# A change to a kernel

A Trainium2 kernel in raw Bass. Each change is traced through the code before it is run; then its result is given, and at the end why.

## The inputs

From the reference program:

~~~python
D_MODEL = 1024
BATCH = 1
SEQ = 512
DEPTH = 2
DEC_BATCH = 1
DEC_SEQ = 64
PAST_LEN = 1024
CHUNK = 64
N_A = DEPTH // 2
N_B = DEPTH - N_A
GROUP = 16
N_GROUPS = D_MODEL // GROUP
P_STATE = 64
HEAD_DIM = 64
V_DIM = 2 * HEAD_DIM
N_HEADS = D_MODEL // V_DIM
D_FF = ((8 * D_MODEL // 3 + 127) // 128) * 128
ROPE_THETA = 10000.0
Q_BLOCK = 128
ALPHA = (2 * DEPTH) ** 0.25
BETA = (8 * DEPTH) ** -0.25
LN_EPS = 1e-5
RMS_EPS = 1e-5
kernel_name = 'yoco_s5_diffattn_streaming_step'
~~~

The reference program's inputs, by name, type and shape:

~~~text
x_prompt: float32 [1, 512, 1024]
x_sample: float32 [1, 64, 1024]
cache_k: float32 [1, 1024, 8, 2, 64]
cache_v: float32 [1, 1024, 8, 128]
state_ssm_re: float32 [1, 1, 64, 64]
state_ssm_im: float32 [1, 1, 64, 64]
ln_g: float32 [2, 3, 1024]
ln_b: float32 [2, 3, 1024]
ffn_w_in: float32 [2, 2, 1024, 5632]
ffn_w_out: float32 [2, 2, 2816, 1024]
ssm_a_re: float32 [1, 64, 64]
ssm_a_im: float32 [1, 64, 64]
ssm_log_dt: float32 [1, 64]
ssm_b_re: float32 [1, 64, 64, 16]
ssm_b_im: float32 [1, 64, 64, 16]
ssm_c_re: float32 [1, 64, 16, 64]
ssm_c_im: float32 [1, 64, 16, 64]
ssm_d: float32 [1, 1024]
ssm_w_glu: float32 [1, 1024, 2048]
attn_w_q: float32 [1, 1024, 1024]
attn_w_kv: float32 [1024, 2048]
attn_lam: float32 [1, 4, 64]
attn_subln_g: float32 [1, 128]
attn_w_o: float32 [1, 1024, 1024]
~~~

## The kernel

This version passes the check below. Parts that the changes do not touch are left out, as marked.

~~~python
import math
from contextlib import ExitStack
import numpy as np
import concourse.bass as bass
from concourse import mybir
F32 = mybir.dt.float32
F32R = mybir.dt.float32r
I32 = mybir.dt.int32
ALU = mybir.AluOpType
ACT = mybir.ActivationFunctionType
AX = mybir.AxisListType
P = 128
D = 1024
DT = D // P
SEQ, DEC, PAST = 512, 64, 1024
T = SEQ + DEC
# ... lines 17 to 20 left out
HD, NH = 64, 8
# ... lines 22 to 26 left out
TT = [(i * P, min(P, T - i * P)) for i in range(5)]
# ... lines 28 to 30 left out
TILES_OF = ((0, 1), (2, 3, 4))
BLK = 4
GB = 16
NGRP = (NT[0] // (BLK * GB), NT[1] // (BLK * GB))
NBLK = (NT[0] // BLK, NT[1] // BLK)
LEVELS = 4
PARTS = (8, 7, 7)
KMAX = 8
RAWS, WS, PSS = 4, 3, 4
FIRST, ROWS = {}, []
def _stage(key, count, k):
    FIRST[key] = len(ROWS)
    ROWS.extend([k] * count)
def _ffn(f, h, parts=(0, 1, 2), held=False):
    for p in parts:
        _stage(("in", f, h, p), 2 * PARTS[p], DT)
        if not (held and p == parts[-1]):
            _stage(("out", f, h, p), DT, PARTS[p])
_ffn(0, 0)
# ... lines 50 to 63 stand in the diff
    _stage(("o", _h), DT, DT)
for _h in range(2):
    _ffn(3, _h)
N_TILES = len(ROWS)
HID = {}
for _f in range(4):
    for _h in range(2):
        for _p in range(len(PARTS)):
# ... lines 72 to 79 stand in the diff
TWO_PI_1 = 6.28125
TWO_PI_2 = float(np.float32(2 * math.pi - TWO_PI_1))
TWO_PI_3 = float(2 * math.pi - TWO_PI_1 - TWO_PI_2)
LN2_1 = 0.693359375
LN2_2 = math.log(2) - LN2_1
ROUND = 1.5 * 2.0 ** 23
LAM_INIT = 0.8 - 0.6 * math.exp(-0.3 * 1)
def wait(eng, sem, value):
    if value > 0:
        eng.wait_ge(sem, value)
def chained(*works):
    for work in works:
        yield from work
def together(*works):
# ... lines 94 to 116 left out
def finish(beside):
    if beside is not None:
        for _ in beside:
            pass
def build(nc, x_prompt, x_sample, cache_k, cache_v, state_re, state_im, ln_g, ln_b, w_in, w_out,
# ... lines 122 to 125 left out
    with ctx:
# ... lines 127 to 197 left out
        xtok += [gm(f"xtok{i}", [P, D]) for i in TILES_OF[1]]
# ... lines 199 to 217 left out
        vtok = km("vtok", [P, 5, D])
# ... lines 219 to 231 left out
        ov = [cm(f"ov{s}", [DEC, P]) for s in range(2)]
# ... lines 233 to 239 left out
        exS = [xa(f"exS{s}", [P, PAST + DEC]) for s in range(2)]
        kTc = [xa(f"kTc{s}", [P, PAST]) for s in range(2)]
        assert xa.at <= vt_at
        sqs = Map(kt_at)("sqs", [DEC, D])
# ... lines 244 to 246 left out
        kTs = Map(ln_end)("kTs", [P, NH, DEC])
        assert ln_end + 4 * NH * DEC <= h_at
# ... lines 249 to 253 left out
        ps = ctx.enter_context(nc.psum_tensor("tile_ps", [P, PSS, 512], F32))
# ... lines 255 to 262 left out
        tile_done = sem("tile_done")
        drained = [sem(f"drained{s}") for s in range(PSS)]
# ... lines 265 to 268 left out
        glu_z = sem("glu_z")
# ... lines 270 to 276 left out
        ln_sd = sem("ln_deviation")
# ... lines 278 to 293 left out
        kv_v = w_kv.rearrange("(k p) c -> p k c", p=P)
# ... lines 295 to 304 left out
        def sp_in(sp, f, h, p):
            n, f0 = FIRST["in", f, h, p], sum(PARTS[:p])
            for i in range(PARTS[p]):
                sp_tile(sp, n + 2 * i, w_in_v[f // 2, f % 2], (f0 + i) * P)
                sp_tile(sp, n + 2 * i + 1, w_in_v[f // 2, f % 2], (FT + f0 + i) * P)
        def sp_out(sp, f, h, p):
            n, f0 = FIRST["out", f, h, p], sum(PARTS[:p])
            for d in range(DT):
                sp_tile(sp, n + d, w_out_v[f // 2, f % 2][:, f0:f0 + PARTS[p]], d * P)
        def sp_ffn(sp, f, h, held=False):
            for p in range(len(PARTS)):
                sp_in(sp, f, h, p)
                if not (held and p == len(PARTS) - 1):
                    sp_out(sp, f, h, p)
        def sp_plain(sp, key, view, count, after=None):
            for i in range(count):
                sp_tile(sp, FIRST[key] + i, view, i * P)
                if after is not None and i == 6:
                    after(sp)
        def sp_glu(sp, h):
            for i in range(DT):
                n = FIRST["glu", h] + 2 * i
# ... lines 327 to 340 left out
        def act_drained(act, n):
            if n:
                act.wait_ge(drained[(n - 1) % PSS], (n - 1) // PSS + 1)
        def pe_tile(pe, n, h, hi, lo, ready=None, have=0):
            pe.wait_ge(w_lo, n + 1)
            wait(pe, drained[n % PSS], n // PSS)
            o, w = ps[:, n % PSS, 0:NT[h]], n % WS
# ... lines 348 to 355 left out
        def bank(n, h):
            return ps[:, n % PSS, 0:NT[h]]
        def pe_plain(pe, key, h, count, have, beside=None):
            for i in range(count):
                pe_tile(pe, FIRST[key] + i, h, xh[h], xl[h], None if i else x_ready[h], have)
                step(beside)
        def pe_in(pe, f, h, p, beside=None):
            for i in range(2 * PARTS[p]):
                pe_tile(pe, FIRST["in", f, h, p] + i, h, xh[h], xl[h], None if i or p else x_ready[h], X_OF_FFN[f])
                step(beside)
        def pe_out(pe, f, h, p, beside=None):
            for d in range(DT):
                pe_tile(pe, FIRST["out", f, h, p] + d, h, hh, hl, None if d else hl_ready, HID[f, h, p])
                step(beside)
        def act_in(act, f, h, p, beside=None):
            N = NT[h]
            for i in range(PARTS[p]):
                n = FIRST["in", f, h, p] + 2 * i
                act.wait_ge(tile_done, n + 1)
                act_drained(act, n)
                nc.scalar.activation(sil[:, 0:N], bank(n, h), ACT.Silu).then_inc(drained[n % PSS], 1)
# ... lines 377 to 379 left out
                act.wait_ge(drained[(n + 1) % PSS], (n + 1) // PSS + 1)
                nc.scalar.copy(hh[:, i, 0:N], hf[:, 0:N]).then_inc(hh_ready, 1)
                step(beside)
        def act_out(act, f, h, p, beside=None):
            act_prepare(act, ("out", f, h, p), DT, beside)
        def act_prepare(act, key, count, beside):
            for i in range(count):
                act_hi(act, FIRST[key] + i + WS)
                step(beside)
        def dve_in(dve, f, h, p, beside=None):
            N = NT[h]
            for i in range(PARTS[p]):
                n = FIRST["in", f, h, p] + 2 * i
# ... lines 393 to 395 left out
                dve.wait_ge(drained[n % PSS], n // PSS + 1)
                wait(dve, hl_ready, HID[f, h, p] + i)
                nc.vector.scalar_tensor_tensor(out=hf[:, 0:N], in0=sil[:, 0:N], scalar=0.5, in1=bank(n + 1, h),
                                               op0=ALU.mult, op1=ALU.mult).then_inc(drained[(n + 1) % PSS], 1)
                dve_lo(dve, n + 1 + WS)
                step(beside)
        def dve_out(dve, f, h, p, beside=None):
            dve_add(dve, ("out", f, h, p), h, 1.0 if p else ALPHA, beside)
        def dve_add(dve, key, h, alpha, beside=None):
            for d in range(DT):
                n = FIRST[key] + d
                dve.wait_ge(tile_done, n + 1)
                nc.vector.scalar_tensor_tensor(out=r[:, d, CS[h]], in0=r[:, d, CS[h]], scalar=alpha, in1=bank(n, h),
                                               op0=ALU.mult, op1=ALU.add).then_inc(drained[n % PSS], 1)
# ... lines 410 to 421 left out
        def pool_in(pool, f, h, p, beside=None):
            N = NT[h]
            for i in range(PARTS[p]):
# ... lines 425 to 431 left out
        def pool_out(pool, f, h, p, beside=None):
            for d in range(DT):
                if p == len(PARTS) - 1:
                    n = FIRST["out", f, h, p] + d
                    pool_sum(pool, LN_OF_FFN[f], h, d, drained[n % PSS], n // PSS + 1)
                step(beside)
        def pool_sum(pool, ln, h, d, ready, count):
            e, N = LN_TURN[ln, h], NT[h]
# ... lines 440 to 450 left out
        def pe_ln(pe, ln, h):
            e, N = LN_TURN[ln, h], NT[h]
            pe.wait_ge(ln_zc, 7 * e + 7)
            nc.tensor.matmul(misc[:, 3, 0:N], ones[:], zc[:, 0:N], start=True, stop=True).then_inc(ln_mm1, 1)
            yield from idle(6)
            pe.wait_ge(ln_zq, 7 * e + 7)
            nc.tensor.matmul(misc[:, 3, 0:N], ones[:], zq[:, 0:N], start=True, stop=True).then_inc(ln_mm2, 1)
            yield from idle(LN_STEPS - 6)
        def act_ln(act, ln, h, split=None):
            e, N = LN_TURN[ln, h], NT[h]
            def square(d):
                act.wait_ge(ln_cent, 8 * e + d + 1)
                if d > 2:
                    act.wait_ge(ln_zq, 7 * e + max(1, d - 3))
                nc.scalar.activation(sq[d % 3][:, 0:N], r[:, d, CS[h]], ACT.Square).then_inc(ln_sq, 1)
            def cast(d):
                if split is not None:
                    act.wait_ge(ln_out, 8 * e + d + 1)
                    nc.scalar.copy(xh[h][:, d, :], r[:, d, CS[h]]).then_inc(xh_ready[h], 1)
            act.wait_ge(ln_mm1, e + 1)
            nc.scalar.activation(cb[:, 0:N], misc[:, 3, 0:N], ACT.Copy, scale=1.0 / D).then_inc(ln_mean, 1)
            yield
            for d in range(0, DT, 2):
                square(d)
                square(d + 1)
                yield
            yield
            act.wait_ge(ln_mm2, e + 1)
            nc.scalar.activation(rstd[:, 0:N], misc[:, 3, 0:N], ACT.Sqrt, scale=1.0 / D,
                                 bias=small[:, 0:1]).then_inc(ln_sd, 1)
            yield from idle(2)
            for d in range(0, DT, 2):
                cast(d)
                cast(d + 1)
                yield
        def dve_ln(dve, ln, h):
            e, N, V = LN_TURN[ln, h], NT[h], nc.vector
            def centre(d):
                V.tensor_tensor(r[:, d, CS[h]], r[:, d, CS[h]], cb[:, 0:N], ALU.subtract).then_inc(ln_cent, 1)
            def scale(d):
                V.tensor_tensor(r[:, d, CS[h]], r[:, d, CS[h]], rstd[:, 0:N], ALU.mult).then_inc(ln_mul, 1)
            def affine(d):
                col = ln * DT + d
                dve.wait_ge(ln_mul, 8 * e + d + 1)
                V.tensor_scalar(r[:, d, CS[h]], r[:, d, CS[h]], vec[:, col:col + 1], vec[:, 48 + col:49 + col],
                                ALU.mult, ALU.add).then_inc(ln_out, 1)
            dve.wait_ge(ln_mean, e + 1)
            for d in range(3):
                centre(d)
            yield
            for d in range(3, 6):
                centre(d)
            yield
            centre(6)
            centre(7)
            yield from idle(4)
            dve.wait_ge(ln_sd, e + 1)
            V.reciprocal(rstd[:, 0:N], rstd[:, 0:N]).then_inc(ln_rstd, 1)
            yield
            dve.wait_ge(ln_rstd, e + 1)
            dve.wait_ge(ln_cent, 8 * e + 8)
            dve.wait_ge(ln_sq, 8 * e + 8)
            for d in range(0, DT, 2):
                scale(d)
                scale(d + 1)
                affine(d)
                affine(d + 1)
                yield
            yield
        def pool_ln(pool, ln, h, split=None):
            e, N = LN_TURN[ln, h], NT[h]
            def add(d):
                pool.wait_ge(ln_sq, 8 * e + d + 1)
                if ln == 0:
                    after_halves(pool)
                squares_issued[0] += 1
                if d == 1:
                    nc.gpsimd.tensor_tensor(zq[:, 0:N], sq[0][:, 0:N], sq[1][:, 0:N], ALU.add).then_inc(ln_zq, 1)
                else:
                    pool.wait_ge(ln_zq, 7 * e + d - 1)
                    nc.gpsimd.tensor_tensor(zq[:, 0:N], zq[:, 0:N], sq[d % 3][:, 0:N], ALU.add).then_inc(ln_zq, 1)
            yield
            add(1)
            yield
            for d in range(2, DT, 2):
                add(d)
                add(d + 1)
                yield
            yield from idle(3)
            for d in range(0, DT, 2):
                if split is not None:
                    pool_lo(pool, h, d, split)
                    pool_lo(pool, h, d + 1, split)
                yield
# ... lines 545 to 551 left out
        def rows_of_x(eng, i):
            t0, n = TT[i]
            eng.dma_start(xtok[i][0:n, :], x_prompt[0, t0:t0 + n, :] if i < 4 else x_sample[0]).then_inc(s_xr[i], 16)
        def act_small(act):
# ... lines 556 to 568 left out
            for ri, c in enumerate((c_re, c_im)):
                cview = c[0].rearrange("(d g) c p -> (g c) d p", d=DT)
                loads += [(craw[:, ri, :, dup, :], cview) for dup in range(2)]
            for ri, b in enumerate((b_re, b_im)):
# ... lines 573 to 576 left out
            for k, (dst, src) in enumerate(loads):
# ... lines 578 to 599 left out
        def pe_setup(pe):
# ... lines 601 to 603 left out
            for d in range(DT):
                for i in TILES_OF[0]:
# ... lines 606 to 621 left out
        def act_setup(act):
# ... lines 623 to 628 left out
            for i in TILES_OF[1]:
                rows_of_x(act, i)
        def pe_second(pe):
            for d in range(DT):
                for i in TILES_OF[1]:
# ... lines 634 to 637 left out
                for i in TILES_OF[1]:
                    t0, n = TT[i]
                    mm = nc.tensor.transpose(misc[:, 3, t0 - 2 * P:t0 - 2 * P + n],
# ... lines 641 to 718 left out
        def v_cmul(dve, orr, oi, ar, ai, br, bi, t0, t1, by=1):
            V = nc.vector
            V.tensor_tensor(t0, ar, br, ALU.mult)
# ... lines 722 to 724 left out
            link(dve, V.tensor_tensor(orr, t0, t1, ALU.subtract))
            if by > 1:
                yield
            V.tensor_tensor(t0, ar, bi, ALU.mult)
# ... lines 729 to 731 left out
            link(dve, V.tensor_tensor(oi, t0, t1, ALU.add))
# ... lines 733 to 738 left out
        def dve_lam(dve):
# ... lines 740 to 748 left out
            link(dve, V.memset(small[0:DEC, 4:5], 1.0))
            link(dve, V.tensor_copy(small[DEC:P, 4:5], small[DEC:P, 1:2]))
# ... lines 751 to 809 left out
        def dve_powers(dve):
            V = nc.vector
            w0, w1 = (tmp[:, 15 + k].rearrange("p (a b) -> p a b", a=2) for k in range(2))
            for k, lk in enumerate(lamp):
# ... lines 814 to 834 left out
        def dve_tables(dve):
            V = nc.vector
            for dt in range(DT):
# ... lines 838 to 841 left out
                for ri, op in ((0, ALU.subtract), (1, ALU.add)):
# ... lines 843 to 846 left out
                    for k, (a, b) in enumerate(((br, lr), (bi, li)) if ri == 0 else ((br, li), (bi, lr))):
# ... lines 848 to 857 left out
        def pool_tables(pool):
# ... lines 859 to 862 left out
            for dt in range(DT):
# ... lines 864 to 868 left out
                for k, (a, b) in enumerate(((cr, lr), (ci, li), (nci, lr), (cr, li))):
# ... lines 870 to 990 left out
        def dve_u4(dve, h):
            tables_stored(dve)
            dve.wait_ge(ln_out, 8 * LN_TURN[0, h] + 8)
            if h:
                dve.wait_ge(s_ym, DT)
            for half in range(2):
                for k, (jj, q) in enumerate(U4_DVE):
# ... lines 998 to 1000 left out
        def dve_scan(dve, h, grp):
# ... lines 1002 to 1005 left out
            def advance(cur, nxt, k, g, n, done=None):
                m = 2 * GB * g * n
                t0, t1 = (t[h][:, 0:m].rearrange("p (r g n) -> p r g n", r=2 * GB, g=g) for t in (sa, sb2))
                lre, lim = (lamp[k][:, grp, i].rearrange("p r q -> p (r q)").unsqueeze(2).unsqueeze(3)
                            .broadcast_to([P, 2 * GB, g, n]) for i in range(2))
                V.tensor_tensor(t0, cur, lre, ALU.mult)
# ... lines 1012 to 1016 left out
                link(dve, V.tensor_tensor(nxt, nxt, t0, ALU.add))
# ... lines 1018 to 1052 left out
        def ysb_free(eng, h, grp):
            if grp:
                eng.wait_ge(x_ready[h], X_GELU + 4)
            elif h:
                eng.wait_ge(x_ready[0], X_GELU + 8)
# ... lines 1058 to 1072 left out
        def dve_s5(dve, h):
            scans = chained(idle(11), paced(packed(dve_scan(dve, h, 0), SCAN_ROOM[h]), SCAN[h]),
                            paced(packed(dve_scan(dve, h, 1), SCAN_ROOM[h]), SCAN[h]))
            return paced(together(dve_u4(dve, h), scans,
                                  chained(idle(outputs_at(h, 0) + 4), dve_y(dve, h, 0)),
                                  chained(idle(outputs_at(h, 1) + 4), dve_y(dve, h, 1))), s5_steps(h))
        SCAN_ROOM = (2000, 2200)
        def act_u4(act, h):
            tables_stored(act)
            act.wait_ge(ln_out, 8 * LN_TURN[0, h] + 8)
            if h:
                act.wait_ge(s_ym, DT)
            for half in range(2):
                for k, (jj, q) in enumerate(U4_ACT):
# ... lines 1087 to 1118 left out
        def act_y(act, h, grp):
# ... lines 1120 to 1122 left out
            for k, (jj, q) in enumerate(Y_ACT):
# ... lines 1124 to 1140 left out
        def act_states(act):
# ... lines 1142 to 1145 left out
            for k, dst in enumerate((p_re, p_im, s_re, s_im)):
                act.dma_start(dst[0, 0].rearrange("(a b) p -> a (b p)", b=2), strow[:, k, :]).then_inc(s_out, 16)
            yield
        def act_s5(act, h):
            return paced(together(act_u4(act, h), act_block_inputs(act, h), act_more_outputs(act, h),
                                  chained(idle(outputs_at(h, 0) + 4), act_y(act, h, 0)),
                                  chained(idle(outputs_at(h, 1) + 4), act_y(act, h, 1),
                                          act_states(act) if h else idle(1))), s5_steps(h))
        def pool_s5(pool, h):
            at = 0
            for grp in range(2):
                yield from idle(outputs_at(h, grp) + 11 - at)
                at = outputs_at(h, grp) + 13
                for d in range(4 * grp, 4 * grp + 4):
                    pool.wait_ge(xh_ready[h], X_GELU + d + 1)
# ... lines 1161 to 1215 left out
        def act_glu(act, h, beside=None):
            for d in range(DT):
                n = FIRST["glu", h] + 2 * d
                act.wait_ge(tile_done, n + 1)
                act_drained(act, n)
                nc.scalar.activation(sil[:, 0:NT[h]], bank(n, h), ACT.Sigmoid).then_inc(drained[n % PSS], 1)
                act_hi(act, n + WS)
                step(beside)
                act_hi(act, n + 1 + WS)
                step(beside)
        def dve_glu(dve, h, beside=None):
            N = NT[h]
            dve.wait_ge(hl_ready, HID[h, 1 - h, 2] + PARTS[2])
            for d in range(DT):
                n = FIRST["glu", h] + 2 * d
                dve_lo(dve, n + WS)
                step(beside)
                dve.wait_ge(tile_done, n + 2)
                dve.wait_ge(drained[n % PSS], n // PSS + 1)
                wait(dve, glu_z, DT * h + d)
                nc.vector.tensor_tensor(hf[:, 0:N], sil[:, 0:N], bank(n + 1, h), ALU.mult
                                        ).then_inc(drained[(n + 1) % PSS], 1)
                dve_lo(dve, n + 1 + WS)
                dve.wait_ge(drained[(n + 1) % PSS], (n + 1) // PSS + 1)
                nc.vector.scalar_tensor_tensor(out=r[:, d, CS[h]], in0=r[:, d, CS[h]], scalar=ALPHA, in1=hf[:, 0:N],
                                               op0=ALU.mult, op1=ALU.add).then_inc(glu_z, 1)
                step(beside)
            dve.wait_ge(glu_z, DT * h + DT)
        def pool_glu(pool, h, beside=None):
            for d in range(DT):
                step(beside)
                pool_sum(pool, 1, h, d, glu_z, DT * h + d + 1)
                step(beside)
        s_swap = sem("halves_swapped")
        s_rot = sem("sine_part")
        s_rope = sem("heads_rotated")
        s_kvt = sem("kv_transposed")
        s_kc = sem("k_rows_copied")
        s_vc = sem("v_rows_copied")
        s_kout = [sem(f"k_stored{s}") for s in range(2)]
        s_cs = sem("rotations_loaded")
        def act_rope(act, key, h, done, beside=None):
            for j in range(NH):
                n = FIRST[key] + j
                act.wait_ge(tile_done, n + 1)
                wait(act, s_rope, done + j)
                for a, b in ((0, 32), (32, 0), (64, 96), (96, 64)):
                    nc.scalar.copy(sil[a:a + 32, 0:NT[h]], ps[b:b + 32, n % PSS, 0:NT[h]]).then_inc(s_swap, 1)
                act_hi(act, n + WS)
                step(beside)
        def dve_rope(dve, key, h, done, dst, beside=None):
            N = NT[h]
            dve.wait_ge(s_cs, 32)
            for j in range(NH):
                n = FIRST[key] + j
                dve.wait_ge(s_swap, 4 * (done + j) + 4)
                nc.vector.tensor_tensor(hf[:, 0:N], bank(n, h), cosT[:, CS[h]], ALU.mult
                                        ).then_inc(drained[n % PSS], 1)
                nc.vector.tensor_tensor(sil[:, 0:N], sil[:, 0:N], sinT[:, CS[h]], ALU.mult).then_inc(s_rot, 1)
                dve.wait_ge(drained[n % PSS], n // PSS + 1)
                dve.wait_ge(s_rot, done + j + 1)
                nc.vector.tensor_tensor(dst[:, j, CS[h]], hf[:, 0:N], sil[:, 0:N], ALU.add).then_inc(s_rope, 1)
                dve_lo(dve, n + WS)
                dve.wait_ge(s_rope, done + j + 1)
                step(beside)
        def act_v(act, h, beside=None):
            for j in range(NH):
                n = FIRST["kv", h] + NH + j
                act.wait_ge(tile_done, n + 1)
                nc.scalar.copy(vT[:, j, CS[h]], bank(n, h)).then_inc(drained[n % PSS], 1)
                act_hi(act, n + WS)
                step(beside)
        def dve_v(dve, h, beside=None):
# ... lines 1289 to 1314 stand in the diff
                nc.scalar.copy(ktok[i % 2][0:n, :], mflat[0:n, 0:1024]).then_inc(s_kc, 1)
                yield
                act.wait_ge(s_kc, i + 1)
                kd = (p_k[0, t0:t0 + n] if i < 4 else s_k[0]).rearrange("t h m d -> t (h m d)")
                act.dma_start(kd, ktok[i % 2][0:n, :]).then_inc(s_kout[i % 2], 16)
                yield
                act.wait_ge(s_vc, i + 1)
# ... lines 1322 to 1330 stand in the diff
                yield from idle(2)
        ITEMS = 4 * NH
        psb = ps[:].rearrange("p (b m) n -> p b m n", b=2)
        s_qs = sem("queries_staged")
        s_sc = sem("scores")
        s_max = sem("maxima")
        s_exp = sem("exponentials")
        s_pr = sem("probabilities")
        s_pt = sem("p_transposed")
        s_ptc = sem("p_copied")
        s_o = sem("pv_done")
        s_oe = sem("o_copied")
        s_zq = sem("qs_cleared")
        v_mx = sem("v_stats")
# ... lines 1345 to 1384 left out
        def vhead(i, h, rows_=P):
            return vtok[0:rows_, i, h * P:(h + 1) * P]
        s_pn = sem("heads_normalised_by_pool")
        def normalise(eng, i):
            n = TT[i][1]
# ... lines 1390 to 1392 left out
        def pool_attn(pool):
            G = nc.gpsimd
            pool.wait_ge(tile_done, FIRST["q", 1])
# ... lines 1396 to 1412 left out
            for it in range(ITEMS):
                i, h, b, _ = item(it)
                pool.wait_ge(s_rope, (3 if i >= 2 else 2) * NH + h + 1)
# ... lines 1416 to 1422 left out
            pool.wait_ge(s_rope, 4 * NH)
# ... lines 1424 to 1432 left out
        def pe_scores(pe, it):
# ... lines 1434 to 1439 left out
            if 2 <= it < 4:
                for n in range(FIRST["o", 0] - PSS + 2 * b, FIRST["o", 0] - PSS + 2 * b + 2):
                    pe.wait_ge(drained[n % PSS], n // PSS + 1)
# ... lines 1443 to 1466 left out
        def pe_attn(pe):
# ... lines 1468 to 1502 left out
            def scores_own(h, b):
# ... lines 1504 to 1508 left out
                nc.tensor.matmul(misc[:, 2 + b, 0:DEC], qd[b][:, :], kTs[:, h, :], start=True, stop=True,
# ... lines 1510 to 1527 left out
            for h in range(NH):
# ... lines 1529 to 1533 left out
                nc.tensor.transpose(misc[0:DEC, 2 + b, P:2 * P], exS[b][:, PAST:PAST + DEC], ident[:]).then_inc(z_pt, 1)
# ... lines 1535 to 1543 left out
                nc.tensor.matmul(misc[:, 2 + b, 2 * P:3 * P], pTS[b][0:DEC, PAST:PAST + P], vhead(4, h, DEC),
# ... lines 1545 to 1583 left out
        def dve_attn(dve):
# ... lines 1585 to 1595 left out
            def shift_s(h, b):
                st = stz[:, b]
                dve.wait_ge(z_own, h + 1)
                V.reduce_max(st[:, 1:2], misc[:, 2 + b, 0:DEC], axis=AX.X).then_inc(z_st, 1)
# ... lines 1600 to 1612 left out
            def finish(h, b):
                dve.wait_ge(z_ov, h + 1)
                V.scalar_tensor_tensor(out=otok[0:DEC, 4, h * P:(h + 1) * P], in0=misc[0:DEC, 2 + b, 2 * P:3 * P],
                                       scalar=stz[0:DEC, b, 6:7], in1=ov[b][:, :],
                                       op0=ALU.mult, op1=ALU.add).then_inc(z_fin, 1)
# ... lines 1618 to 1657 left out
        def dve_attn_end(dve):
            V = nc.vector
            dve.wait_ge(z_fin, NH)
            link(dve, V.tensor_tensor(sqs[:, :], otok[0:DEC, 4, :], otok[0:DEC, 4, :], ALU.mult))
            yield
            V.reduce_sum(ssq[0:DEC, 4 * NH:5 * NH], sqs[:, :].rearrange("p (h e) -> p h e", h=NH),
# ... lines 1664 to 1666 left out
            link(dve, V.reciprocal(nrm[0:DEC, 1, 32:40], nrm[0:DEC, 0, 32:40]))
# ... lines 1668 to 1674 left out
        def act_attn_end(act):
            yield from idle(2)
            act.wait_ge(s_nq, 5)
            nc.scalar.activation(nrm[0:DEC, 0, 32:40], ssq[0:DEC, 32:40], ACT.Sqrt, scale=1.0 / P,
                                 bias=small[0:DEC, 0:1]).then_inc(s_ns, 1)
# ... lines 1680 to 1684 left out
        def pe_attn_end(pe):
# ... lines 1686 to 1688 left out
            for h in range(NH):
                mm = nc.tensor.transpose(misc[:, 0, h * DEC:(h + 1) * DEC], otok[0:DEC, 4, h * P:(h + 1) * P],
                                         ident[0:DEC, 0:DEC])
# ... lines 1692 to 1701 left out
        def act_attn(act):
# ... lines 1703 to 1708 left out
            for it in range(ITEMS):
# ... lines 1710 to 1717 left out
                if it == 8:
                    act.wait_ge(s_rope, 4 * NH)
                    A.copy(kTs[:, :, :], kT[:, :, SEQ:T]).then_inc(s_kts, 1)
            evict(ITEMS - 1)
            def exps_s(h, b):
# ... lines 1723 to 1727 left out
                A.activation(exS[b][:, PAST:PAST + DEC], misc[:, 2 + b, 0:DEC], ACT.Exp, scale=SCALE,
                             bias=st[:, 3:4], accum_out=st[:, 5:6]).then_inc(z_exp, 1)
            exps_s(0, 0)
            for h in range(NH):
# ... lines 1732 to 1735 left out
                A.copy(pTS[b][0:DEC, PAST:PAST + P], misc[0:DEC, 2 + b, P:2 * P]).then_inc(z_ptc, 1)
# ... lines 1737 to 1741 left out
                A.activation(ov[b][:, :], misc[DEC:P, 2 + b, 2 * P:3 * P], ACT.Copy,
                             scale=stz[DEC:P, b, 6:7]).then_inc(z_ov, 1)
# ... lines 1744 to 1754 left out
        def sp_attn(sp):
            sp.wait_ge(tile_done, FIRST["q", 1])
# ... lines 1757 to 1770 left out
        def y_psum(i):
            n = TT[i][1]
            pair = {2: ps[0:n, 0:2], 3: ps[0:n, 2:4]}.get(i, misc[0:n, 2:4])
            return pair.rearrange("p c n -> p (c n)")
        def pe_y_rows(pe, i, d):
            t0, n = TT[i]
            return nc.tensor.transpose(y_psum(i)[:, d * P:(d + 1) * P], r[:, d, t0:t0 + n], ident[:])
        def pe_y_a(pe):
            for i in TILES_OF[0]:
# ... lines 1780 to 1785 left out
        def act_y_a(act):
            for i in TILES_OF[0]:
# ... lines 1788 to 1792 left out
                act.dma_start(y_prompt[0, TT[i][0]:TT[i][0] + P], ytok[i][:, :]).then_inc(s_yo, 16)
                yield from idle(2)
        def pe_y_b(pe):
            pe.wait_ge(s_yca, 2)
            for n in range(N_TILES - PSS, N_TILES):
                pe.wait_ge(drained[n % PSS], n // PSS + 1)
            for d in range(DT):
                pe.wait_ge(ln_out, 8 * 11 + d + 1)
                for i in TILES_OF[1]:
# ... lines 1802 to 1804 left out
        def act_y_b(act):
            for k, i in enumerate((2, 4)):
                act.wait_ge(s_yt, i + 1)
                n = TT[i][1]
                nc.scalar.copy(ytok[i][0:n, :], y_psum(i)).then_inc(s_yca, 1)
                act.wait_ge(s_yca, 3 + k)
                act.dma_start(y_prompt[0, TT[i][0]:TT[i][0] + n] if i < 4 else y_sample[0],
                              ytok[i][0:n, :]).then_inc(s_yo, 16)
        def dve_y_b(dve):
            dve.wait_ge(s_yt, 4)
            nc.vector.tensor_copy(ytok[3][:, :], y_psum(3)).then_inc(s_ycd, 1)
        def sp_y_b(sp):
            sp.wait_ge(s_ycd, 1)
            sp.dma_start(y_prompt[0, TT[3][0]:TT[3][0] + P], ytok[3][:, :]).then_inc(s_yo, 16)
        SECOND, LN0 = 20, 2 * FT + len(PARTS) * DT
        block = ctx.enter_context(nc.Block())
        @block.sync
        def _(sp):
            for i in TILES_OF[0]:
                rows_of_x(sp, i)
            sp_ffn(sp, 0, 0)
# ... lines 1826 to 1838 stand in the diff
            sp_plain(sp, ("o", 0), o_v, DT, after=sp_attn)
            sp_plain(sp, ("o", 1), o_v, DT)
            sp_ffn(sp, 3, 0)
            sp_ffn(sp, 3, 1)
            sp_y_b(sp)
            tables_stored(sp)
            sp.wait_ge(s_kout[0], 48)
            sp.wait_ge(s_kout[1], 32)
            sp.wait_ge(s_out, 16 * (4 + 5))
            sp.wait_ge(s_yo, 80)
        @block.scalar
        def _(act):
            def ffn(f, h, beside=None, parts=(0, 1, 2), held=False):
                for p in parts:
                    act_in(act, f, h, p, beside)
                    if not (held and p == parts[-1]):
                        act_out(act, f, h, p, beside)
            def trig():
                yield from idle(ANGLES)
                act_trig(act)
                yield
            act_setup(act)
            tables = chained(idle(13), paced(trig(), PARAMS), paced(act_tables(act), TABLES))
            beside = together(act_small(act), tables, chained(idle(SECOND), act_second(act)),
                              chained(idle(LN0), act_ln(act, 0, 0), act_s5(act, 0)))
            ffn(0, 0, beside)
            ffn(0, 1, beside, held=True)
            finish(beside)
            act_glu(act, 0)
            beside = act_ln(act, 1, 0, X_LN1)
# ... lines 1869 to 1895 stand in the diff
            act_rope(act, ("q", 0), 0, 2 * NH, beside)
            finish(beside)
            beside = act_attn_start(act)
            act_rope(act, ("q", 1), 1, 3 * NH, beside)
            finish(beside)
            act_attn(act)
            beside = act_attn_end(act)
            act_prepare(act, ("o", 0), DT, beside)
            finish(beside)
            beside = act_ln(act, 4, 0, X_LN4)
            act_prepare(act, ("o", 1), DT, beside)
            finish(beside)
            beside = act_ln(act, 4, 1, X_LN4)
            ffn(3, 0, beside)
            finish(beside)
            beside = chained(act_ln(act, 5, 0), act_y_a(act))
            ffn(3, 1, beside)
            finish(beside)
            finish(act_ln(act, 5, 1))
            act_y_b(act)
        @block.vector
        def _(dve):
            def ffn(f, h, beside=None, held=False):
                for p in range(len(PARTS)):
                    dve_in(dve, f, h, p, beside)
                    if not (held and p == len(PARTS) - 1):
                        dve_out(dve, f, h, p, beside)
            dve_setup(dve)
            tables = chained(idle(13), paced(dve_params(dve), PARAMS),
                             paced(together(dve_tables(dve), dve_powers(dve)), TABLES))
            beside = together(chained(dve_rest(dve), dve_lam(dve)), tables, chained(idle(SECOND), dve_second(dve)),
                              chained(idle(LN0), dve_ln(dve, 0, 0), dve_s5(dve, 0)))
            ffn(0, 0, beside)
            ffn(0, 1, beside, held=True)
            finish(beside)
            dve_glu(dve, 0)
            beside = dve_ln(dve, 1, 0)
# ... lines 1933 to 1957 stand in the diff
            dve.wait_ge(s_kout[1], 32)
            beside = dve_ln(dve, 3, 1)
            dve_rope(dve, ("q", 0), 0, 2 * NH, qT, beside)
            finish(beside)
            beside = dve_attn_start(dve)
            dve_rope(dve, ("q", 1), 1, 3 * NH, qT, beside)
            finish(beside)
            dve_attn(dve)
            beside = dve_attn_end(dve)
            dve_add(dve, ("o", 0), 0, ALPHA, beside)
            finish(beside)
            beside = dve_ln(dve, 4, 0)
            dve_add(dve, ("o", 1), 1, ALPHA, beside)
            finish(beside)
            beside = dve_ln(dve, 4, 1)
            ffn(3, 0, beside)
            finish(beside)
            beside = dve_ln(dve, 5, 0)
            ffn(3, 1, beside)
            finish(beside)
            finish(dve_ln(dve, 5, 1))
            dve_y_b(dve)
        @block.gpsimd
        def _(pool):
            def ffn(f, h, beside=None, held=False):
                for p in range(len(PARTS)):
                    pool_in(pool, f, h, p, beside)
                    if not (held and p == len(PARTS) - 1):
                        pool_out(pool, f, h, p, beside)
            def o_sums(h, beside=None):
                for d in range(DT):
                    n = FIRST["o", h] + d
                    pool_sum(pool, 4, h, d, drained[n % PSS], n // PSS + 1)
                    step(beside)
            pool_setup(pool)
            beside = together(chained(idle(13 + PARAMS), pool_tables(pool)), chained(idle(SECOND), pool_second(pool)),
                              chained(idle(LN0), pool_ln(pool, 0, 0), pool_s5(pool, 0)))
            ffn(0, 0, beside)
            ffn(0, 1, beside, held=True)
            finish(beside)
            pool_glu(pool, 0)
            beside = pool_ln(pool, 1, 0, X_LN1)
# ... lines 2000 to 2016 stand in the diff
            finish(pool_ln(pool, 3, 1, X_LN3))
            pool_attn(pool)
            o_sums(0)
            beside = pool_ln(pool, 4, 0, X_LN4)
            o_sums(1, beside)
            finish(beside)
            beside = pool_ln(pool, 4, 1, X_LN4)
            ffn(3, 0, beside)
            finish(beside)
            beside = pool_ln(pool, 5, 0)
            ffn(3, 1, beside)
            finish(beside)
            finish(pool_ln(pool, 5, 1))
        @block.tensor
        def _(pe):
            def ffn(f, h, beside=None, held=False):
                for p in range(len(PARTS)):
                    pe_in(pe, f, h, p, beside)
                    if not (held and p == len(PARTS) - 1):
                        pe_out(pe, f, h, p, beside)
            pe_setup(pe)
            beside = together(pe_rest(pe), chained(idle(13 + PARAMS), pe_tables(pe)), chained(idle(SECOND), pe_second(pe)),
                              chained(idle(LN0), pe_ln(pe, 0, 0), pe_s5(pe, 0)))
            ffn(0, 0, beside)
            ffn(0, 1, beside, held=True)
            finish(beside)
            pe_plain(pe, ("glu", 0), 0, 2 * DT, X_GELU)
            beside = pe_ln(pe, 1, 0)
# ... lines 2045 to 2067 stand in the diff
            pe_plain(pe, ("q", 0), 0, NH, X_LN3, beside)
            finish(beside)
            beside = pe_attn_start(pe)
            pe_plain(pe, ("q", 1), 1, NH, X_LN3, beside)
            finish(beside)
            pe_attn(pe)
            beside = pe_attn_end(pe)
            pe_plain(pe, ("o", 0), 0, DT, X_ATT, beside)
            finish(beside)
            beside = pe_ln(pe, 4, 0)
            pe_plain(pe, ("o", 1), 1, DT, X_ATT, beside)
            finish(beside)
            beside = pe_ln(pe, 4, 1)
            ffn(3, 0, beside)
            finish(beside)
            beside = chained(pe_ln(pe, 5, 0), pe_y_a(pe))
            ffn(3, 1, beside)
            finish(beside)
            finish(pe_ln(pe, 5, 1))
            pe_y_b(pe)
def rope_tables():
    half = HD // 2
    inv = (10000.0 ** (-np.arange(half) / half)).astype(np.float32)
    pos = np.concatenate([np.arange(SEQ), PAST + np.arange(DEC)]).astype(np.float32)
# ... lines 2092 to 2098 left out
_OUTS = [(1, SEQ, D), (1, DEC, D), (1, 1, GROUPS, PS), (1, 1, GROUPS, PS), (1, SEQ, NH, 2, HD),
         (1, SEQ, NH, 2 * HD), (1, 1, GROUPS, PS), (1, 1, GROUPS, PS), (1, DEC, NH, 2, HD),
         (1, DEC, NH, 2 * HD)]
def kernel(**inputs):
# ... lines 2103 to 2113 left out
    for i, shape in enumerate(_OUTS):
# ... lines 2115 to 2118 left out
~~~

## The check

Each version is built for the chip and then run in the instruction-level simulator with its race detector on. The run must end, and the outputs must be finite and agree with the reference within bounds. A version can fail by a data race, a semaphore race, a deadlock, NaN or inf, wrong values, a read of memory that it has not written, or a refusal by the build. The simulator fills memory that was never written with NaN and refuses most reads of bytes that still belong to an earlier tile.

## Change 1, to the kernel above

~~~diff
--- before.py
+++ after.py
@@ -50,14 +50,13 @@
 _ffn(0, 1, held=True)
 _stage(("glu", 0), 2 * DT, DT)
 _stage(("out", 0, 1, 2), DT, PARTS[2])
-_ffn(1, 0, held=True)
+_ffn(1, 0)
 _stage(("glu", 1), 2 * DT, DT)
-_stage(("out", 1, 0, 2), DT, PARTS[2])
+_stage(("kv", 0), 2 * DT, DT)
 _ffn(1, 1)
-for _h in range(2):
-    _stage(("kv", _h), 2 * DT, DT)
-for _h in range(2):
-    _ffn(2, _h)
+_ffn(2, 0)
+_stage(("kv", 1), 2 * DT, DT)
+_ffn(2, 1)
 for _h in range(2):
     _stage(("q", _h), DT, DT)
 for _h in range(2):
@@ -72,8 +71,8 @@
             HID[_f, _h, _p] = (2 * _f + _h) * FT + sum(PARTS[:_p])
 X_IN, X_GELU, X_LN1, X_LN2, X_LN3, X_ATT, X_LN4 = (8 * i for i in range(7))
 X_OF_FFN = (X_IN, X_LN1, X_LN2, X_LN4)
-LN_TURN = {(0, 0): 0, (1, 0): 1, (0, 1): 2, (1, 1): 3}
-for _l in range(2, 6):
+LN_TURN = {(0, 0): 0, (1, 0): 1, (0, 1): 2, (2, 0): 3, (1, 1): 4, (2, 1): 5}
+for _l in range(3, 6):
     for _h in range(2):
         LN_TURN[_l, _h] = 2 * _l + _h
 LN_OF_FFN = (0, 2, 3, 5)
@@ -1289,26 +1288,30 @@
             for j in range(NH):
                 dve_lo(dve, FIRST["kv", h] + NH + j + WS)
                 step(beside)
-        def pe_kv_rows(pe):
-            for i, (t0, n) in enumerate(TT):
+        def pe_kv_rows(pe, h):
+            for i in TILES_OF[h]:
+                t0, n = TT[i]
                 wait(pe, s_kc, i)
-                if i == 0:
-                    pe.wait_ge(s_rope, 2 * NH)
+                if i == TILES_OF[h][0]:
+                    pe.wait_ge(s_rope, NH * (h + 1))
+                    if h:
+                        pe.wait_ge(ln_sd, LN_TURN[3, 0] + 1)
                 for j in range(NH):
                     mm = nc.tensor.transpose(mflat[0:n, j * P:(j + 1) * P], kT[:, j, t0:t0 + n], ident[:])
                 mm.then_inc(s_kvt, 1)
                 yield
                 wait(pe, s_vc, i)
-                if i == 0:
-                    for q in range(PSS):
-                        pe.wait_ge(drained[q], FIRST["in", 2, 0, 0] // PSS)
+                if i == TILES_OF[h][0]:
+                    for n_ in range(FIRST["kv", h] + 2 * NH - PSS, FIRST["kv", h] + 2 * NH):
+                        pe.wait_ge(drained[n_ % PSS], n_ // PSS + 1)
                 for j in range(NH):
                     mm = nc.tensor.transpose(mflat[0:n, 1024 + j * P:1024 + (j + 1) * P], vT[:, j, t0:t0 + n],
                                              ident[:])
                 mm.then_inc(s_kvt, 1)
                 yield from idle(3)
-        def act_kv_rows(act):
-            for i, (t0, n) in enumerate(TT):
+        def act_kv_rows(act, h):
+            for i in TILES_OF[h]:
+                t0, n = TT[i]
                 yield
                 act.wait_ge(s_kvt, 2 * i + 1)
                 wait(act, s_kout[i % 2], 16 * (i // 2))
@@ -1322,9 +1325,11 @@
                 vd = (p_v[0, t0:t0 + n] if i < 4 else s_v[0]).rearrange("t h e -> t (h e)")
                 act.dma_start(vd, vtok[0:n, i, :]).then_inc(s_out, 16)
                 yield
-        def dve_kv_rows(dve):
-            nc.vector.memset(vtok[DEC:P, 4, :], 0.0)
-            for i, (t0, n) in enumerate(TT):
+        def dve_kv_rows(dve, h):
+            if h:
+                nc.vector.memset(vtok[DEC:P, 4, :], 0.0)
+            for i in TILES_OF[h]:
+                t0, n = TT[i]
                 yield from idle(2)
                 dve.wait_ge(s_kvt, 2 * i + 2)
                 nc.vector.tensor_copy(vtok[0:n, i, :], mflat[0:n, 1024:2048]).then_inc(s_vc, 1)
@@ -1826,13 +1831,12 @@
             sp_ffn(sp, 0, 1, held=True)
             sp_glu(sp, 0)
             sp_out(sp, 0, 1, 2)
-            sp_ffn(sp, 1, 0, held=True)
+            sp_ffn(sp, 1, 0)
             sp_glu(sp, 1)
-            sp_out(sp, 1, 0, 2)
+            sp_plain(sp, ("kv", 0), kv_v, 2 * NH)
             sp_ffn(sp, 1, 1)
-            sp_plain(sp, ("kv", 0), kv_v, 2 * NH)
+            sp_ffn(sp, 2, 0)
             sp_plain(sp, ("kv", 1), kv_v, 2 * NH)
-            sp_ffn(sp, 2, 0)
             sp_ffn(sp, 2, 1)
             sp_plain(sp, ("q", 0), q_v, NH)
             sp_plain(sp, ("q", 1), q_v, NH)
@@ -1869,27 +1873,26 @@
             act_out(act, 0, 1, 2, beside)
             finish(beside)
             beside = chained(act_ln(act, 0, 1), act_s5(act, 1))
-            ffn(1, 0, beside, held=True)
+            ffn(1, 0, beside)
             finish(beside)
             act.dma_start(cosT[:, :], rope_cos).then_inc(s_cs, 16)
             act.dma_start(sinT[:, :], rope_sin).then_inc(s_cs, 16)
-            act_glu(act, 1)
+            beside = act_ln(act, 2, 0, X_LN2)
+            act_glu(act, 1, beside)
+            finish(beside)
             beside = act_ln(act, 1, 1, X_LN1)
-            act_out(act, 1, 0, 2, beside)
-            finish(beside)
-            beside = act_ln(act, 2, 0, X_LN2)
-            ffn(1, 1, beside)
-            finish(beside)
-            beside = act_ln(act, 2, 1, X_LN2)
             act_rope(act, ("kv", 0), 0, 0, beside)
             act_v(act, 0, beside)
             finish(beside)
+            beside = act_kv_rows(act, 0)
+            ffn(1, 1, beside)
+            finish(beside)
+            beside = act_ln(act, 2, 1, X_LN2)
+            ffn(2, 0, beside)
+            finish(beside)
             act_rope(act, ("kv", 1), 1, NH)
             act_v(act, 1)
-            beside = act_kv_rows(act)
-            ffn(2, 0, beside)
-            finish(beside)
-            beside = act_ln(act, 3, 0, X_LN3)
+            beside = chained(act_ln(act, 3, 0, X_LN3), act_kv_rows(act, 1))
             ffn(2, 1, beside)
             finish(beside)
             beside = act_ln(act, 3, 1, X_LN3)
@@ -1933,25 +1936,24 @@
             dve_out(dve, 0, 1, 2, beside)
             finish(beside)
             beside = chained(dve_ln(dve, 0, 1), dve_s5(dve, 1))
-            ffn(1, 0, beside, held=True)
-            finish(beside)
-            dve_glu(dve, 1)
+            ffn(1, 0, beside)
+            finish(beside)
+            beside = dve_ln(dve, 2, 0)
+            dve_glu(dve, 1, beside)
+            finish(beside)
             beside = dve_ln(dve, 1, 1)
-            dve_out(dve, 1, 0, 2, beside)
-            finish(beside)
-            beside = dve_ln(dve, 2, 0)
-            ffn(1, 1, beside)
-            finish(beside)
-            beside = dve_ln(dve, 2, 1)
             dve_rope(dve, ("kv", 0), 0, 0, kT, beside)
             dve_v(dve, 0, beside)
             finish(beside)
+            beside = dve_kv_rows(dve, 0)
+            ffn(1, 1, beside)
+            finish(beside)
+            beside = dve_ln(dve, 2, 1)
+            ffn(2, 0, beside)
+            finish(beside)
             dve_rope(dve, ("kv", 1), 1, NH, kT)
             dve_v(dve, 1)
-            beside = dve_kv_rows(dve)
-            ffn(2, 0, beside)
-            finish(beside)
-            beside = dve_ln(dve, 3, 0)
+            beside = chained(dve_ln(dve, 3, 0), dve_kv_rows(dve, 1))
             ffn(2, 1, beside)
             finish(beside)
             dve.wait_ge(s_kout[0], 48)
@@ -2000,17 +2002,16 @@
             pool_out(pool, 0, 1, 2, beside)
             finish(beside)
             beside = chained(pool_ln(pool, 0, 1), pool_s5(pool, 1))
-            ffn(1, 0, beside, held=True)
-            finish(beside)
-            pool_glu(pool, 1)
-            beside = pool_ln(pool, 1, 1, X_LN1)
-            pool_out(pool, 1, 0, 2, beside)
+            ffn(1, 0, beside)
             finish(beside)
             beside = pool_ln(pool, 2, 0, X_LN2)
-            ffn(1, 1, beside)
-            finish(beside)
-            finish(pool_ln(pool, 2, 1, X_LN2))
-            ffn(2, 0)
+            pool_glu(pool, 1, beside)
+            finish(beside)
+            finish(pool_ln(pool, 1, 1, X_LN1))
+            ffn(1, 1)
+            beside = pool_ln(pool, 2, 1, X_LN2)
+            ffn(2, 0, beside)
+            finish(beside)
             beside = pool_ln(pool, 3, 0, X_LN3)
             ffn(2, 1, beside)
             finish(beside)
@@ -2045,23 +2046,22 @@
             pe_out(pe, 0, 1, 2, beside)
             finish(beside)
             beside = chained(pe_ln(pe, 0, 1), pe_s5(pe, 1))
-            ffn(1, 0, beside, held=True)
-            finish(beside)
-            pe_plain(pe, ("glu", 1), 1, 2 * DT, X_GELU)
+            ffn(1, 0, beside)
+            finish(beside)
+            beside = pe_ln(pe, 2, 0)
+            pe_plain(pe, ("glu", 1), 1, 2 * DT, X_GELU, beside)
+            finish(beside)
             beside = pe_ln(pe, 1, 1)
-            pe_out(pe, 1, 0, 2, beside)
-            finish(beside)
-            beside = pe_ln(pe, 2, 0)
+            pe_plain(pe, ("kv", 0), 0, 2 * NH, X_LN2, beside)
+            finish(beside)
+            beside = pe_kv_rows(pe, 0)
             ffn(1, 1, beside)
             finish(beside)
             beside = pe_ln(pe, 2, 1)
-            pe_plain(pe, ("kv", 0), 0, 2 * NH, X_LN2, beside)
+            ffn(2, 0, beside)
             finish(beside)
             pe_plain(pe, ("kv", 1), 1, 2 * NH, X_LN2)
-            beside = pe_kv_rows(pe)
-            ffn(2, 0, beside)
-            finish(beside)
-            beside = pe_ln(pe, 3, 0)
+            beside = chained(pe_ln(pe, 3, 0), pe_kv_rows(pe, 1))
             ffn(2, 1, beside)
             finish(beside)
             beside = pe_ln(pe, 3, 1)
~~~

### Trace

1. The hunks in order.
- Stage list: `("out",1,0,2)` moves back inside `_ffn(1,0)`. The order becomes ffn(1,0), glu 1, kv 0, ffn(1,1), ffn(2,0), kv 1, ffn(2,1). Tile numbers n, and so weight slots n%3, shift.
- `LN_TURN`: (2,0)=3, (1,1)=4, (2,1)=5. The `ln_*` semaphore targets follow.
- `pe_kv_rows`, `act_kv_rows`, `dve_kv_rows`: split by half. They touch `mflat`/`misc`, `kT`, `vT`, `vtok`, `ktok`, `s_kvt`, `s_kc`, `s_vc`, `s_kout`.
- SP: the weight stream is put in the new order.
- ACT, DVE, Pool and PE programs: LN(2,0) runs beside glu 1, LN(1,1) beside kv 0, rows 0 beside ffn(1,1), LN(2,1) beside ffn(2,0), and rows 1 after LN(3,0) beside ffn(2,1). Shared scratch involved: `sil`, `hf`, `zc`, `zq`, `sq`, `cb`, `rstd`, misc bank 3.

2. Stage order against engine order. SP, ACT, DVE and PE all run ffn(1,0), glu 1, kv 0, ffn(1,1), ffn(2,0), kv 1, ffn(2,1), which is the order of `ROWS`; Pool runs the same order without kv 0 and kv 1. FFN order is still (1,0),(1,1),(2,0),(2,1), so `HID = (2f+h)*FT + ...` still counts `hl_ready` correctly. `dve_glu(1)` waits for `HID[1,0,2]+7`, the end of ffn(1,0)'s hidden tiles. These counts close.

3. LN turns. The issue order is (0,1)=2, (2,0)=3, (1,1)=4, (2,1)=5, (3,0)=6, (3,1)=7, and the fallback `2*_l+_h` gives 6 and 7 for l=3. Pool's sums run in order too: ffn(1,0) part 2 feeds turn 3, glu 1 feeds turn 4, ffn(1,1) feeds 5. The counts agree.

4. Can LN(2,0) beside glu 1 deadlock? Step by step:
- ACT: s1 `cb`, s2 to s5 squares, s7 sqrt.
- DVE: s1 to s3 centre, s7 reciprocal, s8 to s11 scale and affine.
- Pool: s2 add(1), s3 to s5 adds 2 to 7.
- PE: s1 mm1, s7 mm2.

Pool's s2 follows `pool_sum` d=0, which needs glu_z 9. DVE reaches that after its s1, and s1 needs only ACT's s1. ACT's s3 square(3) needs ln_zq 21+1, Pool's s2. Pool's s5 follows sum 1 (glu_z 10), and ACT's sil for d=1 precedes its s3. PE's mm2 sits after glu tile 6 and needs Pool's s5. ACT's s7 follows sil 3, whose tile 6 is issued before mm2. No cycle appears in the printed lines.

5. `xh[0]` and `xl[0]` rewritten by LN(2,0) while glu 1 streams: glu 1 reads `xh[1]`, `xl[1]`. The last readers of half 0 were ffn(1,0)'s in-tiles, and the sums that LN(2,0) needs depend on those. Closed.

6. `sil` across the new boundary glu 1 to kv 0. Let G = FIRST["glu",1]. kv tile 0 is G+16. At d=7 of the glu, ACT writes `sil` from bank G+14, and DVE reads it:
`nc.vector.tensor_tensor(hf[:, 0:N], sil[:, 0:N], bank(n + 1, h), ALU.mult).then_inc(drained[(n + 1) % PSS], 1)` with n+1 = G+15.
The next writer of `sil` is now `act_rope(act, ("kv", 0), 0, 0, beside)` with j=0:
`act.wait_ge(tile_done, n + 1)`, then `wait(act, s_rope, done + j)`, then `nc.scalar.copy(sil[a:a + 32, 0:NT[h]], ps[...])`.
Here done+j = 0, and `wait` issues nothing for 0. What orders the DVE read of d=7 before this copy?

7. Through tile_done. PE issues G+16 after `pe.wait_ge(w_lo, n + 1)`, i.e. G+17, and drained for tile G+12. In `dve_glu`, `dve_lo(n + 1 + WS)` with WS=3 makes tile G+16 when n+1 = G+13, at d=6. The drain of G+12 is ACT's own Sigmoid at d=6. Both come before d=7's multiply. PE does not wait for the drain of G+15, whose bank (G+15)%4 differs from (G+16)%4.

8. Through x_ready. PE's tile G+16 waits for `x_ready[0]` from LN(2,0). ACT's casts are s9 to s12 of sixteen steps, i.e. d=4 and d=5. Pool's `pool_lo` calls are s9 to s12 too, and its s12 follows `pool_sum` d=5 (glu_z 14). DVE's affine ends at s11, d=5. None of these comes after the d=7 multiply.

9. Through ACT's own tail. After the last Sigmoid ACT issues `act_hi(G+17)` and `act_hi(G+18)`. The body of `act_hi` is left out. Its need is a loaded raw tile and a free weight slot, which G+15 frees by tile_done, not by a drain. `finish(beside)` finds LN(2,0) already ended. The new generator `act_ln(act, 1, 1, X_LN1)` first runs at `step(beside)` after rope j=0's copies, so its ln_mm1 wait comes too late.

10. Comparison with other boundaries. `act_in` and `act_glu` call `act_drained(act, n)`, which waits for the drain of n-1 and so covers this read. `act_rope` has no such call. At kv 1 and q 0 the preceding tiles are FFN out tiles, eight of them after the last `sil` use. At kv 0 to ffn(1,1), DVE waits s_rope in `dve_rope` before the `dve_lo` work of `dve_v`, which PE's w_lo wait carries to ACT. Glu 1 to kv 0 is adjacent, and the old order kept eight out tiles after the glu.

11. Do the bytes overlap? The glu read is `sil[:, 0:NT[1]]` and rope writes `sil[.., 0:NT[0]]` on all four 32-partition groups. Same buffer from column 0, a write against a read by two engines. The Trainium skill's architecture page says engines run in parallel and synchronise only through semaphores, so nothing else supplies the order. The first copy waits for one more PE tile, so values may often survive, but no chain of waits links the two accesses.

12. `hf` at the same boundary: rope's `hf` writer is DVE, and `dve_glu` ends with `dve.wait_ge(glu_z, DT*h+DT)`, after its reads. Closed.

13. KV rows. V transposes use mflat 1024:2048, banks 2 and 3 of misc. For h=0 the waits on `drained` of the last four kv 0 tiles come after ACT's turn-4 sqrt read, issued at s7 during rope. For h=1, K rows wait `ln_sd` for turn 6. s_kc and s_vc targets run 0..4 over TILES_OF in order. `s_kout` still totals 48 and 32. The `kT`, `vT` reads are of written halves. No fault there. The earlier write of `vtok` may touch aliased S5 memory, but the map lines are left out.

14. Weighing: the counts agree and no cycle was found. The one firm fault is the unordered pair on `sil`, DVE read of glu 1 d=7 against ACT's first rope copy of kv 0. It is missing on every schedule as an ordering, and a race detector should report it before any value differs. The remaining doubt is in the body of `act_hi`. The forecast is a data race.

Verdict before the run: it fails with a data race (chance of passing: 13 in 100).

### Result

The version failed with a data race.

~~~text
RaceCondition: Single-core race (core 0)
WRITE(sil_76) without proper synchronization with prior op READ(sil_76) which is DVE instruction #1073, but this WRITE is only synchronized with DVE instructions through #1070.
Prior Instruction I-8003 : DVE TensorTensor wait:S[glu_z]>=15 out=[dt.float32@hf_77_set:[[320, 128], [1, 320]]] in=[dt.float32@sil_76_set:[[320, 128], [1, 320]], dt.float32@tile_ps_set+1536:[[2048, 128], [1, 320]]] op=AluOpType.mult  update:S[drained3]++1
Current Instruction I-3217 : ACT TensorCopy wait:S[tile_done]>=237 out=[dt.float32@sil_76_set:[[320, 32], [1, 256]]] in=[dt.float32@tile_ps_set+65536:[[2048, 32], [1, 256]]]  update:S[halves_swapped]++1
~~~

## Trying a fix

Steps 6 to 11 found it. I-8003 is the `dve_glu` multiply at d=7 (`glu_z` 15, tile 235, `drained3`); I-3217 is `act_rope`'s first copy for tile 236. A repair can supply the drain of tile 235; `act_drained` in `act_rope` covers every rope call.

~~~diff
--- before.py
+++ after.py
@@ -1258,4 +1258,5 @@
                 n = FIRST[key] + j
                 act.wait_ge(tile_done, n + 1)
+                act_drained(act, n)
                 wait(act, s_rope, done + j)
                 for a, b in ((0, 32), (32, 0), (64, 96), (96, 64)):
~~~

For n = 236 ACT waits for `drained[3]` at 59, the increment on the reading multiply itself. DVE reaches that multiply with work ACT has already issued, so no cycle arises. At later heads the tile n-1 drain precedes the `s_rope` count already awaited. The next increment of that bank's semaphore follows PE's wait for the counted one. The remaining risk is a second fault hidden by the first, above all aliasing of `vtok` or `ktok` in left-out map lines. Chance of passing: 72 in 100.

The patched version passed the check.

The run confirms that `act_drained(act, n)` in `act_rope` removes the race and that no deadlock or further fault shows in the simulator; the patched version was not run on a chip. It cures the fault. At heads after the first the wait adds nothing new. At kv 1 and q 0 it also holds the first copy until DVE drains the preceding output tile, which this fault does not require.

## Why change 1 failed

Engines run in parallel and only semaphores order them, as the Trainium skill's architecture page says, so the first writer of a shared buffer needs a wait that reaches its last reader. Before the change, ffn(1,1), ending in eight output tiles drained by `dve_add`, stood in front of kv 0, and PE's drain waits on those tiles carried ACT past every earlier DVE read. The hazard is real on a chip: a late multiply would take rope data for the sigmoid. How often that happens was not measured.

The trace in hindsight. The forecast was right. Steps 6 to 9 decided it, and they hold. Step 9 rested on the left-out body of `act_hi`; the message settles that it adds no order reaching the d=7 multiply. Step 13 took the banks of `mflat` without its printed definition and left the `vtok` aliasing open. The patched version, which differs only in this wait, passed, so the simulator has no objection there.

To carry over. When stages that share a scratch buffer are reordered, check that the new first writer is ordered after the old last reader, for example by a wait on that read's own increment or, where a compute instruction reads, on that of a later compute instruction of the same engine, directly or through a chain of waits, or by an explicit drain. A count wait that is zero on the first trip gives no order on that trip.
